# A change to a kernel

A Trainium2 kernel in raw Bass for eight cores. Each change is traced through the code before it is run; then its result is given, and at the end why.

## The inputs

From the reference program:

~~~python
D_MODEL = 1024
BATCH = 16
SEQ = 2048
DEPTH = 1
D_RNN = D_MODEL
H_R = 16
DH_R = D_RNN // H_R
RG_C = 8.0
CONV_W = 4
D_M = D_MODEL
H_M = 4
DH_M = D_M // H_M
CHUNK = 128
IN_SIZES = [D_RNN, D_RNN, D_M, D_M, D_M, H_M, H_M, D_MODEL, D_MODEL]
D_IN = sum(IN_SIZES)
EPS = 1e-6
def setup_inputs(seed: int = 0) -> dict:
    key = jax.random.key(seed)
    ks = jax.random.split(key, 24)
    L = DEPTH
    nrm = lambda k, shape, scale: jax.random.normal(k, shape, jnp.float32) * scale
    u = jax.random.uniform(ks[9], (L, D_RNN), jnp.float32, minval=0.9, maxval=0.999)
    s = u ** (1.0 / RG_C)
    rg_lambda = jnp.log(s) - jnp.log1p(-s)
    ml_b_f = jnp.broadcast_to(jnp.linspace(3.0, 6.0, H_M, dtype=jnp.float32), (L, H_M)) + nrm(ks[16], (L, H_M), 0.01)
    return {
        "x": nrm(ks[0], (BATCH, SEQ, D_MODEL), 1.0),
        "g_pre": 1.0 + nrm(ks[1], (L, D_MODEL), 0.05),
        "w_in": nrm(ks[2], (L, D_MODEL, D_IN), D_MODEL ** -0.5),
        "rg_conv_w": nrm(ks[3], (L, CONV_W, D_RNN), CONV_W ** -0.5),
        "rg_conv_b": nrm(ks[4], (L, D_RNN), 0.02),
        "rg_w_a": nrm(ks[5], (L, H_R, DH_R, DH_R), DH_R ** -0.5),
        "rg_b_a": nrm(ks[6], (L, D_RNN), 0.02),
        "rg_w_x": nrm(ks[7], (L, H_R, DH_R, DH_R), DH_R ** -0.5),
        "rg_b_x": nrm(ks[8], (L, D_RNN), 0.02),
        "rg_lambda": rg_lambda,
        "ml_conv_w": nrm(ks[10], (L, CONV_W, D_M), CONV_W ** -0.5),
        "ml_conv_b": nrm(ks[11], (L, D_M), 0.02),
        "ml_w_q": nrm(ks[12], (L, H_M, DH_M, DH_M), DH_M ** -0.5),
        "ml_w_k": nrm(ks[13], (L, H_M, DH_M, DH_M), DH_M ** -0.5),
        "ml_w_v": nrm(ks[14], (L, H_M, DH_M, DH_M), DH_M ** -0.5),
        "ml_b_i": nrm(ks[15], (L, H_M), 0.1),
        "ml_b_f": ml_b_f,
        "ml_norm_g": 1.0 + nrm(ks[17], (L, D_M), 0.05),
        "ml_skip": 1.0 + nrm(ks[18], (L, D_M), 0.05),
        "w_branch_r": nrm(ks[19], (L, D_RNN, D_MODEL), D_RNN ** -0.5),
        "w_branch_m": nrm(ks[20], (L, D_M, D_MODEL), D_M ** -0.5),
        "w_out": nrm(ks[21], (L, D_MODEL, D_MODEL), D_MODEL ** -0.5),
        "g_post": 1.0 + nrm(ks[22], (L, D_MODEL), 0.05),
    }
~~~

## The kernel

This version passes the check below. Parts that the changes do not touch are left out, as marked.

~~~python
import numpy as np
from contextlib import ExitStack
import concourse.bass as bass
import concourse.mybir as mybir
from concourse.bass_utils import run_bass_kernel_spmd
F32 = mybir.dt.float32
BF16 = mybir.dt.bfloat16
ALU = mybir.AluOpType
AF = mybir.ActivationFunctionType
D = 1024
KC = 8
T = 512
NSUB = 4
H = 4
EPS = 1e-6
NRING = 14
NYR = 14
NYM = 14
MATS = ("rx", "rz", "mx", "mz", "mo", "gr", "gm", "br", "bm", "wo")
PV_GPRE, PV_RCB, PV_RBA, PV_RBX, PV_LAM, PV_MCB, PV_MNG, PV_MSK = range(8)
PV_RCW = 8
PV_MCW = 12
NPV = 16
class Queue:
    def __init__(self, eng, ride):
        self.eng = eng
        self.ride = ride
        self.passed = {}
        self.held = None
    def wait_ge(self, sem, value):
        if value <= 0 or self.passed.get(sem.name, 0) >= value:
            return
        self.passed[sem.name] = value
        if self.held is not None:
            self.eng.wait_ge(*self.held)
        self.held = (sem, value)
        if not self.ride:
            self.stand()
    def stand(self):
        if self.held is not None:
            self.eng.wait_ge(*self.held)
            self.held = None
    def on(self, inst):
        if self.held is not None:
            inst._wait_ge(*self.held)
            self.held = None
        return inst
    def act(self, out, in_, func, **kw):
        if "accum_out" in kw:
            self.stand()
        return self.on(self.eng.activation(out, in_, func, **kw))
    def tt(self, out, a, b, op):
        return self.on(self.eng.tensor_tensor(out, a, b, op))
    def ts(self, out, a, s1, s2, op0, op1=None):
        if s2 is None:
            return self.on(self.eng.tensor_scalar(out, a, s1, None, op0))
        return self.on(self.eng.tensor_scalar(out, a, s1, s2, op0, op1))
    def stt(self, out, a, s, b, op0, op1):
        return self.on(self.eng.scalar_tensor_tensor(out, a, s, b, op0, op1))
    def scan(self, out, d0, d1, init, op0, op1):
        return self.on(self.eng.tensor_tensor_scan(out, d0, d1, init, op0, op1))
    def cp(self, out, in_):
        return self.on(self.eng.tensor_copy(out, in_))
    def memset(self, ap, val):
        return self.on(self.eng.memset(ap, val))
    def dma(self, out, in_, **kw):
        self.stand()
        return self.eng.dma_start(out=out, in_=in_, **kw)
def units_of(step, t, i, s):
    if step in ("MX", "MZ", "RX", "RZ"):
        return (step.lower(), 2 * i + s, 1)
    if step == "MO" and s == 0:
        return ("mo", 2 * i, 2)
    if step in ("GR", "GM", "BR", "BM"):
        return (step.lower(), i, 1)
    if step == "WO" and i % 2 == 0:
        return ("wo", 4 * s, 4)
    return None
def gap_steps(t, h, NT):
    gaps = [[] for _ in range(10)]
    if h == 3 and t < NT - 1:
        gaps[1] += [("GA", t + 1, 0, 0)]
    if t > 0:
        merge = [(k, t - 1, d, 0) for d in range(KC) for k in ("GM", "GR", "BM", "BR")]
        counts = ((2, 0, 2, 2, 2, 0, 0, 1, 1, 2), (2, 1, 1, 2, 1, 0, 0, 0, 0, 1),
                  (2, 1, 1, 2, 2, 0, 0, 0, 0, 1), (0, 1, 1, 1, 0, 0, 0, 0, 0, 0))
        done = sum(sum(c) for c in counts[:h])
        for gap, n in zip(gaps, counts[h]):
            for _ in range(n):
                gap.append(merge[done])
                done += 1
    if h in (1, 2) and t < NT - 1:
# ... lines 93 to 111 left out
        gaps[6] += [("MX", n, i, 1)]
        gaps[7] += [("RX", n, i, 0)]
        gaps[8] += [("RX", n, i, 1)]
    if h == 3 and t > 0:
        p = t - 1
        for s in range(NSUB):
            gaps[4 + s] += [("WO", p, s, 0), ("WO", p, s, 1), ("WM", p, s, 0)]
            gaps[5 + s] += [("WY", p, s, 0)]
    return gaps
def period(t, h, prev, gaps):
    if prev:
        yield ("E0", *prev, 0)
    yield ("CV", t, h, 0)
    if prev:
# ... lines 126 to 160 left out
    yield ("VV", t, h, 0)
    yield from gaps[3]
    yield ("MO", t, h, 0)
    yield ("KB", t, h, 1)
    yield ("VV", t, h, 1)
    yield ("RA", t, h, 0)
    yield from gaps[4]
    yield ("MO", t, h, 1)
    yield ("LC", t, h, 0)
    yield ("L0", t, h, 0)
    yield from gaps[5]
    for s in range(1, NSUB):
        yield ("LC", t, h, s)
        yield ("L0", t, h, s)
        yield ("L2", t, h, s - 1)
# ... lines 176 to 178 left out
    yield ("RS", t, h, 0)
    yield ("L2", t, h, 3)
    yield from gaps[9]
    if t == 0 and h < 3:
        yield ("QW", t, h + 1, 0)
def steps(NT):
    yield ("X1", 0, 0, 0)
    for s in range(NSUB):
        if s < NSUB - 1:
            yield ("X1", 0, 0, s + 1)
        yield ("X2", 0, 0, s)
        yield ("X3", 0, 0, s)
    yield ("DM", -1, 3, 0)
    yield ("DR", -1, 3, 0)
    yield ("GA", 0, 0, 0)
    yield ("MX", 0, 0, 0)
    yield ("MX", 0, 0, 1)
    yield ("GB", 0, 0, 0)
    yield ("RX", 0, 0, 0)
    yield ("GB", 0, 1, 0)
    yield ("RX", 0, 0, 1)
    yield ("GB", 0, 2, 0)
    prev = None
    for t in range(NT):
        for h in range(H):
            yield from period(t, h, prev, gap_steps(t, h, NT))
            prev = (t, h)
    p = NT - 1
    yield ("E0", *prev, 0)
    yield ("GM", p, 0, 0)
    yield ("RB", *prev, 0)
    yield ("E1", *prev, 0)
    yield ("EH", *prev, 0)
    yield ("RB", *prev, 1)
    yield ("RZ", *prev, 0)
    yield ("RY", *prev, 0)
    yield ("ET", *prev, 0)
    yield ("RZ", *prev, 1)
    yield ("RY", *prev, 1)
    yield ("GR", p, 0, 0)
    yield ("BM", p, 0, 0)
    yield ("BR", p, 0, 0)
    for d in range(1, KC):
        for k in ("GM", "GR", "BM", "BR"):
            yield (k, p, d, 0)
    for s in range(NSUB):
        yield ("WO", p, s, 0)
        if s > 0:
            yield ("WY", p, s - 1, 0)
        yield ("WO", p, s, 1)
        yield ("WM", p, s, 0)
    yield ("WY", p, 3, 0)
def build(NSEQ, S):
    NTILE = S // T
    NT = NSEQ * NTILE
    STEPS = list(steps(NT))
    nc = bass.Bass("TRN2", target_bir_lowering=False)
    es = ExitStack()
    def dram(name, shape, dt, kind):
        return nc.dram_tensor(name, list(shape), dt, kind=kind).ap()
    x_d = dram("x", [NSEQ * S, D], F32, "ExternalInput")
    wbig_d = dram("wbig", [40, 2, 128, KC, 128], F32, "ExternalInput")
    wqkv_d = dram("wqkv", [3, 128, 8, 256], F32, "ExternalInput")
    wgate_d = dram("wgate", [2, 128, 8, 128], F32, "ExternalInput")
# ... lines 243 to 248 left out
    out_d = dram("out", [NSEQ * S, D], F32, "ExternalOutput")
    wbf_d = dram("wbf", [40, 2, 128, KC, 128], BF16, "Internal")
    def sb(name, shape, dt=F32):
        return es.enter_context(nc.sbuf_tensor("s_" + name, list(shape), dt))
    ring = sb("ring", [128, NRING, KC, 128], BF16)
    xt = sb("xt", [128, 3, D])
# ... lines 255 to 274 left out
    wv = sb("wv", [128, 8, 256], BF16)
    wa = sb("wa", [128, 8, 128], BF16)
    wx = sb("wx", [128, 8, 128], BF16)
# ... lines 278 to 288 left out
    u32 = sb("u32", [128, 2, T])
# ... lines 290 to 305 left out
    c32 = sb("c32", [128, 2, T])
# ... lines 307 to 322 left out
    trm = sb("trm", [128, 2, T])
    y1 = sb("y1", [128, T])
    yT = sb("yT", [128, KC, T], BF16)
    obuf = sb("obuf", [128, D])
# ... lines 327 to 329 left out
    wqT = yT[:, 0:4, :].rearrange("p a (b c) -> p (a b) c", b=2)
    wkT = yT[:, 4:8, :].rearrange("p a (b c) -> p (a b) c", b=2)
    def gate_rows(t):
        if t == 0:
            return trm[0:4, 0, :], y1[0:4, :], trm[0:4, 1, :]
        return c32[0:4, 0, :], xs[0:4, :].bitcast(F32), c32[0:4, 1, :]
    wif32 = szm[:, 0, 0:64].rearrange("p (a b) -> p a b", b=8)
    ps = es.enter_context(nc.psum_tensor("ps", [128, 8, 512], F32))
    def bank(b):
        return ps[:, b, :]
    def bank_bf(b):
        return ps[:, b, :].bitcast(BF16)
    def sem(name):
        return es.enter_context(nc.semaphore(name))
    ld_const, ld_wif, ld_head0, ld_heads = [sem(n) for n in ("ld_const", "ld_wif", "ld_head0", "ld_heads")]
    ld_ring = [sem("ld_ring%d" % i) for i in range(NRING)]
    st_ring = [sem("st_ring%d" % i) for i in range(NRING)]
    ld_cast = [sem("ld_cast%d" % i) for i in range(NRING)]
    ld_gpost = sem("ld_gpost")
    ld_x = [sem("ld_x0"), sem("ld_x1"), sem("ld_x2"), sem("ld_x3")]
    ld_res = [sem("ld_res0"), sem("ld_res1"), sem("ld_res2")]
    st_out = [sem("st_out0"), sem("st_out1"), sem("st_out2")]
    pe_xT, pe_if, pe_gt, pe_rx, pe_ru, pe_rg, pe_rz = [
        sem(n) for n in ("pe_xT", "pe_if", "pe_gt", "pe_rx", "pe_ru", "pe_rg", "pe_rz")]
    pe_mx, pe_mc, pe_mz, pe_q, pe_qw, pe_kb, pe_vv, pe_mo = [
        sem(n) for n in ("pe_mx", "pe_mc", "pe_mz", "pe_q", "pe_qw", "pe_kb", "pe_vv", "pe_mo")]
    pe_dc, pe_p, pe_hT, pe_gr, pe_br, pe_gm, pe_bm, pe_wo = [
        sem(n) for n in ("pe_dc", "pe_p", "pe_hT", "pe_gr", "pe_br", "pe_gm", "pe_bm", "pe_wo")]
    a_pt, a_ss, a_xs, a_lf, a_ex, a_u, a_ti, a_a, a_sq, a_tz = [
        sem(n) for n in ("a_pt", "a_ss", "a_xs", "a_lf", "a_ex", "a_u", "a_ti", "a_a", "a_sq", "a_tz")]
    a_c, a_cb, a_mz, a_q, a_v, a_to, a_C, a_hn, a_tf, a_ss2 = [
        sem(n) for n in ("a_c", "a_cb", "a_mz", "a_q", "a_v", "a_to", "a_C", "a_hn", "a_tf", "a_ss2")]
    v_set, v_xnT, v_gst, v_g, v_gx, v_rh, v_wt, v_rxb, v_u, v_b, v_hs, v_hh, v_yr = [
        sem(n) for n in ("v_set", "v_xnT", "v_gst", "v_g", "v_gx", "v_rh", "v_wt", "v_rxb", "v_u", "v_b",
                         "v_hs", "v_hh", "v_yr")]
    v_mxb, v_qw, v_kb, v_wn, v_sm, v_C, v_hm, v_den, v_bn, v_mv, v_ep, v_nm, v_t1, v_ym = [
        sem(n) for n in ("v_mxb", "v_qw", "v_kb", "v_wn", "v_sm", "v_C", "v_hm", "v_den", "v_bn", "v_mv", "v_ep", "v_nm",
                         "v_t1", "v_ym")]
    v_y1, v_y2, v_yT, v_ob = [sem(n) for n in ("v_y1", "v_y2", "v_yT", "v_ob")]
    p_set, p_rstd, p_dgR, p_hoR, p_hiR, p_dgM, p_hoM, p_hiM, p_c0, p_h0, p_scm, p_rs, p_ms, p_m2, p_rs2, p_out, p_wif = [
        sem(n) for n in ("p_set", "p_rstd", "p_dgR", "p_hoR", "p_hiR", "p_dgM", "p_hoM", "p_hiM", "p_c0", "p_h0",
                         "p_scm", "p_rs", "p_ms", "p_m2", "p_rs2", "p_out", "p_wif")]
    ROUND = (0, 1, 2, 3, 6)
    BANK_L = (4, 7)
    BANK_DC = 5
    groups = []
    for st, t, i, s in STEPS:
# ... lines 377 to 422 left out
    BANK = {key: ROUND[k % 5] for k, (key, _) in enumerate(groups)}
    EMPTIED = {key: (groups[k - 5][1] if k >= 5 else []) for k, (key, _) in enumerate(groups)}
    def used_up(st, t, i, s):
        g = 4 * t + i
        n = 2 * g + s
        return {"MX": (pe_mx, n + 1), "MZ": (pe_mz, n + 1), "RX": (pe_rx, n + 1), "RZ": (pe_rz, n + 1),
                "MO": (pe_mo, 2 * g + 2), "GR": (pe_gr, 8 * t + i + 1), "GM": (pe_gm, 8 * t + i + 1),
                "BR": (pe_br, 8 * t + i + 1), "BM": (pe_bm, 8 * t + i + 1),
                "WO": (pe_wo, 8 * t + 2 * (i + 1) + s + 1)}[st]
    LAST_STEP = {(st, t, i, s): x for x, (st, t, i, s) in enumerate(STEPS)}
    SLOT, LOADED, LOADS_AT, STORES_AT, STORED, STORE_STEP = {}, {}, {}, {}, {}, {}
    pos, at = 0, -1
# ... lines 435 to 438 left out
    for x, (st, t, i, s) in enumerate(STEPS):
# ... lines 440 to 448 left out
        waits = [[] for _ in range(w)]
# ... lines 450 to 474 left out
        for k in range(w):
            where = when[k] + 4 if first and when[k] >= 0 else when[k]
            assert where < x
            LOADS_AT.setdefault((where, first), []).append((st, t, i, s, k, waits[k]))
    def slot_of(st, t, i, s):
        if st == "MO":
            s = 0
        elif st == "WO":
            i -= i % 2
        return SLOT[st, t, i, s]
    def loaded(st, t, i, s):
        if st == "MO":
            s = 0
        elif st == "WO":
            i -= i % 2
        return LOADED[st, t, i, s]
    def dsc(t, h, s):
        return dlt[:, t % 2, s * 4 + h:s * 4 + h + 1]
    def x_rows(k):
        if k < 4:
            return (xt[:, k, :] if k < 3 else obuf[:]), ld_x[k], 16
        return xt[:, 0, :], ld_x[0], 16 * (k - 2)
    def res_rows(k):
        t, s = divmod(k, 4)
        return ((1, 2 * t), (2, t), (0, t), (1, 2 * t + 1))[s]
    def yr_slot(t, c):
        return (KC * t + c) % NYR
    def ym_slot(t, c):
        return (KC * t + c) % NYM
    def tensor_program(eng):
        q = Queue(eng, True)
        def mm(out, lhsT, rhs, start, stop):
            return q.on(eng.matmul(out, lhsT, rhs, start=start, stop=stop))
        def empty_bank(*key):
            for sem_, value in EMPTIED[key]:
                q.wait_ge(sem_, value)
            return bank(BANK[key])
        def proj(out, st, t, i, s, rhs):
            q.wait_ge(*loaded(st, t, i, s))
            w = ring[:, slot_of(st, t, i, s)]
            for k in range(KC):
                inst = mm(out, w[:, k, :], rhs(k), k == 0, k == KC - 1)
            return inst
        for st, t, i, s in STEPS:
# ... lines 519 to 523 left out
            def xn(k, t=t):
                return xnT[:, t % 3, k, :]
            if st == "X3":
                q.wait_ge(v_set, 1)
                q.wait_ge(a_xs, 4 * t + s + 1)
                empty_bank("xT", t, s)
                b = bank_bf(BANK["xT", t, s])
# ... lines 531 to 560 left out
                    inst = mm(b, dgM[:, s, jj, :], mxb[:, s, jj:jj + T], jj == 0, jj == 3)
                inst.then_inc(pe_mc, 1)
            elif st == "MZ":
                proj(empty_bank("mz", n), st, t, i, s, xn).then_inc(pe_mz, 1)
            elif st == "QW":
                q.wait_ge(ld_head0, 80)
                q.wait_ge(ld_heads, 80 if i > 0 else 0)
                for e in range(2):
                    b = empty_bank("qw", 2 * g + e)
                    for kc in range(2):
                        inst = mm(b[:, 0:256], wqT[:, i * 2 + kc, e * 128:(e + 1) * 128], wkT[:, i * 2 + kc, :],
                                  kc == 0, kc == 1)
                    inst.then_inc(pe_qw, 1)
# ... lines 574 to 677 left out
    def scalar_program(eng):
# ... lines 679 to 683 left out
        for st, t, i, s in STEPS:
# ... lines 685 to 744 left out
            elif st == "MO":
                q.wait_ge(pe_mo, n + 1)
                q.wait_ge(v_bn, 4 * g)
                q.act(to_[:, 2 * s:2 * s + 2, :].rearrange("p a b -> p (a b)"), bank(BANK["mo", n]), AF.Tanh,
                      scale=0.5).then_inc(a_to, 1)
            elif st == "LC":
                par = s % 2
# ... lines 752 to 759 left out
                q.wait_ge(v_wt, 2 * t + 2)
                q.act(Cbf[:, par, :, 0:257], Cst[:, hc, :, 0:257], AF.Copy, scale=dsc(t, i, s)).then_inc(a_C, 1)
            elif st == "EH":
                q.wait_ge(v_nm, g + 1)
                q.wait_ge(pe_hT, g)
                for s2 in range(NSUB):
                    q.act(hn[:, s2, :], to_[:, s2, :], AF.Identity, bias=nmr[:, s2:s2 + 1],
                          scale=rs4[:, s2:s2 + 1]).then_inc(a_hn, 1)
            elif st == "RC":
                q.wait_ge(pe_ru, n + 1)
                q.wait_ge(pe_rg, 2 * (n - 1))
                q.act(ubf[:, s, :], bank(BANK["ru", n]), AF.Identity, bias=pv[:, PV_RCB, c:c + 1]).then_inc(a_u, 1)
                q.wait_ge(v_b, n - 1)
                q.act(u32[:, s, :], bank(BANK["ru", n]), AF.Identity, bias=pv[:, PV_RCB, c:c + 1]).then_inc(a_u, 1)
            elif st == "RG":
                q.wait_ge(pe_rg, 2 * n + 1)
                q.act(tr[:, s, :], bank(BANK["ra", n]), AF.Tanh, bias=hba[:, c:c + 1], scale=0.5).then_inc(a_ti, 1)
                q.wait_ge(pe_rg, 2 * n + 2)
                q.wait_ge(v_yr, n - 1)
                q.act(ti[:, s, :], bank(BANK["ri", n]), AF.Tanh, bias=hbx[:, c:c + 1], scale=0.5).then_inc(a_ti, 1)
            elif st == "RE":
                q.wait_ge(a_ti, 2 * n + 1)
                q.wait_ge(v_hs, 2 * n - 3)
                q.act(a_t[:, s, :], tr[:, s, :], AF.Exp, bias=cvh[:, c:c + 1], scale=cvh[:, c:c + 1]).then_inc(a_a, 1)
                q.act(a2s[:, s, :], tr[:, s, :], AF.Exp, bias=cv1[:, c:c + 1], scale=cv1[:, c:c + 1]).then_inc(a_a, 1)
            elif st == "RS":
                for p in range(2):
                    q.wait_ge(a_a, 2 * (2 * g + p) + 2)
                    q.act(a2s[:, p, :], a2s[:, p, :], AF.Sqrt, bias=1.0, scale=-1.0).then_inc(a_sq, 1)
            elif st == "RZ":
                q.wait_ge(pe_rz, n + 1)
                q.wait_ge(v_yr, n - 1)
                q.act(tz[:, s, :], bank(BANK["rz", n]), AF.Tanh, scale=0.5).then_inc(a_tz, 1)
            elif st == "GM":
                q.wait_ge(pe_gm, 8 * t + i + 1)
                q.wait_ge(pe_gt, 2)
                q.wait_ge(v_y1, 8 * t + i)
                q.act(trm[:, 0, :], bank(BANK["gm", t, i]), AF.Tanh, scale=0.5).then_inc(a_tf, 1)
            elif st == "GR":
                q.wait_ge(pe_gr, 8 * t + i + 1)
                q.wait_ge(v_yT, 8 * t + i)
                q.act(trm[:, 1, :], bank(BANK["gr", t, i]), AF.Tanh, scale=0.5).then_inc(a_tf, 1)
            elif st == "WO":
                m = 8 * t + 2 * i + s
                q.wait_ge(pe_wo, m + 1)
                q.wait_ge(p_m2, 2 * (4 * t + i - 1))
                q.wait_ge(a_ss2, m)
                q.act(junk[:], bank(BANK["wo", t, i, s]), AF.Square,
                      accum_out=ss2[:, i % 2, s:s + 1]).then_inc(a_ss2, 1)
    def vector_program(eng):
        q = Queue(eng, True)
        q.wait_ge(ld_const, 64)
        q.cp(ident[:], ident32[:]).then_inc(v_set, 1)
        for c in range(4):
# ... lines 814 to 821 left out
        for st, t, i, s in STEPS:
# ... lines 823 to 828 left out
            if st == "X3":
                q.wait_ge(pe_xT, 4 * t + s + 1)
                q.wait_ge(pe_gr, 8 * (t - 2))
                q.tt(xnT[:, t % 3, :, s * 128:(s + 1) * 128], bank_bf(BANK["xT", t, s]).rearrange("p (k t) -> p k t", k=KC),
                     pv[:, PV_GPRE, :].unsqueeze(2).to_broadcast([128, KC, 128]), ALU.mult).then_inc(v_xnT, 1)
            elif st == "GB" and i == 0:
                if tl == 0:
# ... lines 836 to 847 left out
                q.cp(Bc[:], g_B[:, T - 1:T]).then_inc(v_g, 1)
                q.tt(g_A, g_A, g_B, ALU.subtract).then_inc(v_g, 1)
            elif st == "GB" and i == 1:
                q.wait_ge(v_g, 8 * t + 3)
# ... lines 852 to 925 left out
            elif st == "E0":
# ... lines 927 to 930 left out
                q.wait_ge(v_mv, 4 * g + 4)
                q.stt(epsv[:], epsv[:], 4.0 * EPS, mv[:, :, 1], ALU.mult, ALU.add).then_inc(v_ep, 1)
            elif st == "E1":
                q.wait_ge(p_rs, g + 1)
                q.wait_ge(a_hn, 4 * g)
                q.stt(nmr[:], mv[:, :, 0], -1.0, rs4[:], ALU.mult, ALU.mult).then_inc(v_nm, 1)
            elif st == "ET":
                b = bank_bf(BANK["hT", g])
                for e in range(2):
                    m = 2 * g + e
                    ce = 2 * i + e
                    q.wait_ge(pe_hT, g + 1)
                    q.wait_ge(p_scm, m + 1)
                    q.stt(scm[:, e, :], b[:, e * 512:(e + 1) * 512], pv[:, PV_MNG, ce:ce + 1], scm[:, e, :],
                          ALU.mult, ALU.add).then_inc(v_t1, 1)
                    q.wait_ge(v_t1, m + 1)
                    q.wait_ge(a_mz, m + 1)
                    q.wait_ge(pe_bm, 8 * ((8 * t + ce - NYM) // 8) + 8)
                    q.tt(ymT[:, ym_slot(t, ce), :], scm[:, e, :], szm[:, e, :], ALU.mult).then_inc(v_ym, 1)
            elif st == "RA":
                for p in range(2):
                    m = 2 * g + p
                    q.wait_ge(a_ti, 2 * m + 2)
                    q.wait_ge(a_u, 2 * m + 2)
                    q.stt(u32[:, p, :], ti[:, p, :], 1.0, u32[:, p, :], ALU.add, ALU.mult).then_inc(v_u, 1)
            elif st == "RB":
                q.wait_ge(a_sq, n + 1)
                q.wait_ge(v_u, n + 1)
                q.tt(a2s[:, s, :], a2s[:, s, :], u32[:, s, :], ALU.mult).then_inc(v_b, 1)
                q.wait_ge(v_b, n + 1)
                q.wait_ge(a_a, 2 * n + 2)
                if tl == 0:
# ... lines 963 to 965 left out
                q.wait_ge(v_yr, n - 1)
                q.scan(ti[:, s, :], a_t[:, s, :], a2s[:, s, :], hst[:, c:c + 1], ALU.mult, ALU.add).then_inc(v_hs, 1)
                q.wait_ge(v_hs, 2 * n + 1)
                q.cp(hst[:, c:c + 1], ti[:, s, T - 1:T]).then_inc(v_hs, 1)
            elif st == "RY":
                q.wait_ge(a_tz, n + 1)
                q.wait_ge(v_hs, 2 * n + 2)
                q.stt(ti[:, s, :], bank(BANK["rz", n]), 0.25, ti[:, s, :], ALU.mult, ALU.mult).then_inc(v_hh, 1)
                q.wait_ge(v_hh, n + 1)
                q.wait_ge(pe_br, 8 * ((8 * t + c - NYR) // 8) + 8)
                q.stt(yrT[:, yr_slot(t, c), :], tz[:, s, :], 1.0, ti[:, s, :], ALU.add, ALU.mult).then_inc(v_yr, 1)
            elif st == "BM":
                m = 8 * t + i
                q.wait_ge(pe_bm, m + 1)
                q.wait_ge(a_tf, 16 * t + 2 * i + 1)
                q.wait_ge(v_yT, m)
                q.stt(y1[:], trm[:, 0, :], 1.0, bank(BANK["bm", t, i]), ALU.add, ALU.mult).then_inc(v_y1, 1)
            elif st == "BR":
                m = 8 * t + i
                q.wait_ge(pe_br, m + 1)
                q.wait_ge(a_tf, 16 * t + 2 * i + 2)
                q.stt(trm[:, 1, :], trm[:, 1, :], 1.0, bank(BANK["br", t, i]), ALU.add, ALU.mult).then_inc(v_y2, 1)
                q.wait_ge(v_y1, m + 1)
                q.wait_ge(v_y2, m + 1)
                q.wait_ge(pe_wo, 8 * t)
                q.tt(yT[:, i, :], y1[:], trm[:, 1, :], ALU.add).then_inc(v_yT, 1)
            elif st == "WY":
                k = 4 * t + i
                osl = i % 2
                q.wait_ge(ld_gpost, 16)
                q.wait_ge(p_rs2, k + 1)
                q.wait_ge(p_out, k)
                for hf in range(2):
                    q.stt(obuf[:, hf * 512:(hf + 1) * 512], bank(BANK["wo", t, i, hf]), rs2[:, osl:osl + 1],
                          gpost_bc[:, hf * 512:(hf + 1) * 512], ALU.mult, ALU.mult).then_inc(v_ob, 1)
    def gpsimd_program(eng):
        q = Queue(eng, True)
        def first_weights(st, t, i, s, k, waits):
            kind, c, w = units_of(st, t, i, s)
            for sem_, value in waits:
                q.wait_ge(sem_, value)
            slot = SLOT[st, t, i, s]
            pair, half = divmod(c + k, 2)
            q.dma(ring[:, slot + k], wbig_d[4 * MATS.index(kind) + pair, half],
                  max_dma_last_dim=4096).then_inc(ld_cast[slot], 16)
        q.memset(wif[:], 0.0).then_inc(p_set, 1)
        q.memset(ones4[:], 1.0)
        q.memset(one1[:], 1.0)
        q.memset(neghalf[:], -0.5)
        q.memset(hst[:], 0.0).then_inc(p_h0, 1)
        q.memset(wva[:], 0.0).then_inc(p_set, 1)
        ahead = LOADS_AT[-1, True]
        q.wait_ge(p_set, 2)
        for x, (st, t, i, s) in enumerate(STEPS):
            g = 4 * t + i
            seq, tl = divmod(t, NTILE)
            for ld in LOADS_AT.get((x, True), []):
                first_weights(*ld)
            if st == "X1":
                k = 4 * t + s
                q.wait_ge(a_ss, k + 1)
                q.ts(ms[:, s:s + 1], ss[:, s:s + 1], 1.0 / D, EPS, ALU.mult, ALU.add).then_inc(p_ms, 1)
                q.wait_ge(p_ms, k + 1)
                q.wait_ge(a_xs, k - 3)
                q.tt(rstd[:, s:s + 1], ms[:, s:s + 1], neghalf[:, 0:1], ALU.pow).then_inc(p_rstd, 1)
                if k == 0:
                    q.wait_ge(ld_x[1], 16)
                if k < 2:
                    for ld in ahead[2 * k:2 * k + 2]:
                        first_weights(*ld)
                elif k == 2:
                    q.wait_ge(p_set, 1)
                    q.wait_ge(ld_wif, 16)
                    q.cp(wif[:, :, 0:4], wif32[:, :, 0:4]).then_inc(p_wif, 1)
                    q.cp(wif[:, :, 32:36], wif32[:, :, 4:8]).then_inc(p_wif, 1)
                elif k == 3:
                    small = ((wqT, wqkv_d[0]), (wkT, wqkv_d[1]), (wv[:], wqkv_d[2]), (wa[:], wgate_d[0]),
                             (wx[:], wgate_d[1]))
                    for dst, src in small:
                        q.dma(dst[:, 0:2], src[:, 0:2]).then_inc(ld_head0, 16)
                    for ld in ahead[4:10]:
                        first_weights(*ld)
                    for dst, src in small:
                        q.dma(dst[:, 2:8], src[:, 2:8], max_dma_last_dim=4096).then_inc(ld_heads, 16)
                    for ld in ahead[10:]:
                        first_weights(*ld)
            elif st in ("DM", "DR"):
                buf, hist, dg, row0 = (mxb, hisM, dgM, PV_MCW) if st == "DM" else (rxb, hisR, dgR, PV_RCW)
                v_in, pec, p_ho, p_hi, p_dg = ((v_mxb, pe_mc, p_hoM, p_hiM, p_dgM) if st == "DM" else
                                               (v_rxb, pe_ru, p_hoR, p_hiR, p_dgR))
                if g >= 0:
# ... lines 1057 to 1060 left out
                if gn == 4 * NT:
                    continue
                q.wait_ge(ld_const, 64)
                for e in range(2):
                    q.wait_ge(pec, 2 * gn + e - 1)
                    if (gn // 4) % NTILE == 0:
                        q.memset(buf[:, e, 0:3], 0.0).then_inc(p_hi, 1)
                    else:
                        q.wait_ge(p_ho, 2 * (gn - 4) + e + 1)
                        q.cp(buf[:, e, 0:3], hist[:, 2 * (gn % 4) + e, :]).then_inc(p_hi, 1)
                q.wait_ge(v_set, 1)
                for e in range(2):
                    for jj in range(4):
                        inst = q.ts(dg[:, e, jj, :], ident[:], pv[:, row0 + jj, 2 * (gn % 4) + e:2 * (gn % 4) + e + 1],
                                    0.0, ALU.mult, ALU.add)
                    inst.then_inc(p_dg, 1)
                if st == "DM" and (gn // 4) % NTILE == 0:
                    q.wait_ge(v_C, 2 * (4 * (gn - 4) + 4))
                    q.wait_ge(a_C, 4 * (gn - 4) + 4)
                    q.memset(Cst[:, gn % 4, :, :], 0.0).then_inc(p_c0, 1)
            elif st == "SC":
                for e in range(2):
                    m = 2 * g + e
                    ce = 2 * i + e
                    q.wait_ge(a_c, m + 1)
                    q.wait_ge(v_ym, m - 1)
                    q.ts(scm[:, e, :], c32[:, e, :], pv[:, PV_MSK, ce:ce + 1], 0.0, ALU.mult, ALU.add).then_inc(p_scm, 1)
            elif st == "E0":
                q.wait_ge(v_ep, 2 * g + 2)
                q.wait_ge(v_nm, g)
                q.wait_ge(a_hn, 4 * g)
                q.tt(rs4[:], epsv[:], neghalf[:], ALU.pow).then_inc(p_rs, 1)
            elif st == "RY" and i == 3 and s == 1 and tl == NTILE - 1 and t < NT - 1:
                q.wait_ge(v_hs, 2 * (2 * g + s) + 2)
                q.memset(hst[:], 0.0).then_inc(p_h0, 1)
            elif st == "WM":
                k = 4 * t + i
                osl = i % 2
                q.wait_ge(a_ss2, 2 * k + 2)
                q.tt(ms2[:, osl:osl + 1], ss2[:, osl, 0:1], ss2[:, osl, 1:2], ALU.add).then_inc(p_m2, 1)
                q.wait_ge(p_m2, 2 * k + 1)
                q.ts(ms2[:, osl:osl + 1], ms2[:, osl:osl + 1], 1.0 / D, 4.0 * EPS, ALU.mult, ALU.add).then_inc(p_m2, 1)
                q.wait_ge(p_m2, 2 * k + 2)
                q.wait_ge(v_ob, 2 * k - 2)
                q.tt(rs2[:, osl:osl + 1], ms2[:, osl:osl + 1], neghalf[:, 0:1], ALU.pow).then_inc(p_rs2, 1)
            elif st == "WY":
                k = 4 * t + i
                q.wait_ge(v_ob, 2 * k + 2)
                b, used = res_rows(k)
                q.wait_ge(ld_res[b], 16 * (used + 1))
                q.tt(xt[:, b, :], obuf[:], xt[:, b, :], ALU.add).then_inc(p_out, 1)
    def sync_program(eng):
        q = Queue(eng, False)
        def rows(t, s):
            seq, tl = divmod(t, NTILE)
            r0 = seq * S + tl * T + s * 128
            return slice(r0, r0 + 128)
        def weights(st, t, i, s, k, waits):
            kind, c, w = units_of(st, t, i, s)
            for sem_, value in waits:
                q.wait_ge(sem_, value)
            slot = SLOT[st, t, i, s]
            pair, half = divmod(c + k, 2)
            q.dma(ring[:, slot + k], wbf_d[4 * MATS.index(kind) + pair, half]).then_inc(ld_ring[slot], 16)
        def keep_weights(st, t, i, s):
            kind, c, w = units_of(st, t, i, s)
            slot = SLOT[st, t, i, s]
            q.wait_ge(*LOADED[st, t, i, s])
            for k in range(w):
                pair, half = divmod(c + k, 2)
                q.dma(wbf_d[4 * MATS.index(kind) + pair, half], ring[:, slot + k]).then_inc(st_ring[slot + k], 16)
        def input_rows(k):
            if k < 4 * NT:
                if k >= 4:
                    q.wait_ge(a_xs, k)
                if k >= 8 and k % 4 == 0:
                    q.wait_ge(st_out[0], 16 * (k // 4 - 2))
                xin, ld, value = x_rows(k)
                q.dma(xin, x_d[rows(k // 4, k % 4), :]).then_inc(ld, 16)
        def residual_rows(k):
            if k < 4 * NT:
                b, used = res_rows(k)
                q.wait_ge(a_xs, min(4 * (k // 4 + 3), 4 * NT) if b == 0 else 4)
                q.wait_ge(st_out[b], 16 * used)
                q.dma(xt[:, b, :], x_d[rows(k // 4, k % 4), :]).then_inc(ld_res[b], 16)
        def store_rows(k):
            b = res_rows(k)[0]
            q.wait_ge(p_out, k + 1)
            q.dma(out_d[rows(k // 4, k % 4), :], xt[:, b, :]).then_inc(st_out[b], 16)
        store_at, reload_at = {}, {}
        for x, (st, t, i, s) in enumerate(STEPS):
            if st == "WY":
                store_at.setdefault(min(x + 2, len(STEPS) - 1), []).append(4 * t + i)
                if i != 2:
                    reload_at.setdefault(min(x + 4, len(STEPS) - 1), []).append(4 * t + (3, 5, 0, 4)[i])
                elif t == NT - 2:
                    reload_at.setdefault(min(x + 4, len(STEPS) - 1), []).append(4 * t + 6)
            elif st == "MZ" and i == 3 and s == 1 and t > 0:
                reload_at.setdefault(x, []).append(4 * (t - 1) + 2)
        for dst, src in ((ident32[:], cid_d), (pv[:], pvec_d), (bif[:], bif_d), (maskT[:], cmask_d)):
            q.dma(dst, src).then_inc(ld_const, 16)
        for k in range(4):
            input_rows(k)
        q.dma(wif32, wif_d).then_inc(ld_wif, 16)
        for x, (st, t, i, s) in enumerate(STEPS):
            if st == "X2" and (s < 3 or t == 0) and 4 * t + s >= 3:
                input_rows(4 * t + s + 1)
            elif st == "MZ" and i == 0 and s == 1 and t > 0:
                input_rows(4 * (t + 1))
            elif st == "QW" and i == 0:
                q.dma(gpost_bc[:], gpost_d.partition_broadcast(128)).then_inc(ld_gpost, 16)
            elif st == "QW" and i == 1:
                residual_rows(0)
                residual_rows(1)
            if x in STORES_AT:
                keep_weights(*STORES_AT[x])
            for k in store_at.get(x, []):
                store_rows(k)
            for k in reload_at.get(x, []):
                residual_rows(k)
            for ld in LOADS_AT.get((x, False), []):
                weights(*ld)
        for k in range(NRING):
            q.wait_ge(st_ring[k], 16 * nstore[k])
        q.wait_ge(st_out[0], 16 * NT)
        q.wait_ge(st_out[1], 16 * 2 * NT)
        q.wait_ge(st_out[2], 16 * NT)
    block = es.enter_context(nc.Block())
    @block.tensor
    def _(e):
        tensor_program(e)
    @block.scalar
    def _(e):
        scalar_program(e)
    @block.vector
    def _(e):
        vector_program(e)
    @block.gpsimd
    def _(e):
        gpsimd_program(e)
    @block.sync
    def _(e):
        sync_program(e)
    es.close()
    return nc
def prep_weights(inp):
# ... lines 1207 to 1221 left out
    for n in ("ml_w_q", "ml_w_k", "ml_w_v"):
        W = np.asarray(inp[n][0], f)
        if n != "ml_w_v":
            W = W.transpose(0, 2, 1)
# ... lines 1226 to 1228 left out
    for n in ("rg_w_a", "rg_w_x"):
        W = np.asarray(inp[n][0], f)
        G = np.zeros((128, 8, 128), f)
# ... lines 1232 to 1248 left out
_NC_CACHE = {}
def kernel(**inputs):
    x = np.asarray(inputs["x"], np.float32)
    B, S, _ = x.shape
# ... lines 1253 to 1264 left out
    res = run_bass_kernel_spmd(nc, in_maps, core_ids=list(range(ncores)))
# ... lines 1266 to 1268 left out
~~~

## The check

Each version is built for the chip and then run in the instruction-level simulator with its race detector on. The run must end, and the outputs must be finite and agree with the reference within bounds. A version can fail by a data race, a semaphore race, a deadlock, NaN or inf, wrong values, a read of memory that it has not written, or a refusal by the build. The simulator fills memory that was never written with NaN and refuses most reads of bytes that still belong to an earlier tile.

## Change 1, to the kernel above

~~~diff
--- before.py
+++ after.py
@@ -83,7 +83,7 @@
     if t > 0:
         merge = [(k, t - 1, d, 0) for d in range(KC) for k in ("GM", "GR", "BM", "BR")]
         counts = ((2, 0, 2, 2, 2, 0, 0, 1, 1, 2), (2, 1, 1, 2, 1, 0, 0, 0, 0, 1),
-                  (2, 1, 1, 2, 2, 0, 0, 0, 0, 1), (0, 1, 1, 1, 0, 0, 0, 0, 0, 0))
+                  (2, 1, 1, 2, 2, 0, 0, 0, 0, 2), (0, 1, 1, 0, 0, 0, 0, 0, 0, 0))
         done = sum(sum(c) for c in counts[:h])
         for gap, n in zip(gaps, counts[h]):
             for _ in range(n):
@@ -115,8 +115,9 @@
     if h == 3 and t > 0:
         p = t - 1
         for s in range(NSUB):
-            gaps[4 + s] += [("WO", p, s, 0), ("WO", p, s, 1), ("WM", p, s, 0)]
-            gaps[5 + s] += [("WY", p, s, 0)]
+            at = (3, 4, 6, 7)[s]
+            gaps[at] += [("WO", p, s, 0), ("WO", p, s, 1), ("WM", p, s, 0)]
+            gaps[at + 1] += [("WY", p, s, 0)]
     return gaps
 def period(t, h, prev, gaps):
     if prev:
@@ -164,9 +165,9 @@
     yield ("KB", t, h, 1)
     yield ("VV", t, h, 1)
     yield ("RA", t, h, 0)
+    yield ("LC", t, h, 0)
     yield from gaps[4]
     yield ("MO", t, h, 1)
-    yield ("LC", t, h, 0)
     yield ("L0", t, h, 0)
     yield from gaps[5]
     for s in range(1, NSUB):
@@ -182,13 +183,13 @@
     if t == 0 and h < 3:
         yield ("QW", t, h + 1, 0)
 def steps(NT):
+    yield ("DM", -1, 3, 0)
     yield ("X1", 0, 0, 0)
     for s in range(NSUB):
         if s < NSUB - 1:
             yield ("X1", 0, 0, s + 1)
         yield ("X2", 0, 0, s)
         yield ("X3", 0, 0, s)
-    yield ("DM", -1, 3, 0)
     yield ("DR", -1, 3, 0)
     yield ("GA", 0, 0, 0)
     yield ("MX", 0, 0, 0)
@@ -208,19 +209,25 @@
     yield ("GM", p, 0, 0)
     yield ("RB", *prev, 0)
     yield ("E1", *prev, 0)
+    yield ("RZ", *prev, 0)
+    yield ("GR", p, 0, 0)
+    yield ("RY", *prev, 0)
     yield ("EH", *prev, 0)
+    yield ("GM", p, 1, 0)
+    yield ("GR", p, 1, 0)
+    yield ("ET", *prev, 0)
     yield ("RB", *prev, 1)
-    yield ("RZ", *prev, 0)
-    yield ("RY", *prev, 0)
-    yield ("ET", *prev, 0)
     yield ("RZ", *prev, 1)
     yield ("RY", *prev, 1)
-    yield ("GR", p, 0, 0)
     yield ("BM", p, 0, 0)
+    yield ("GM", p, 2, 0)
     yield ("BR", p, 0, 0)
-    for d in range(1, KC):
+    yield ("BM", p, 1, 0)
+    yield ("BR", p, 1, 0)
+    for d in range(2, KC):
         for k in ("GM", "GR", "BM", "BR"):
-            yield (k, p, d, 0)
+            if (k, d) != ("GM", 2):
+                yield (k, p, d, 0)
     for s in range(NSUB):
         yield ("WO", p, s, 0)
         if s > 0:
@@ -347,8 +354,8 @@
     ld_cast = [sem("ld_cast%d" % i) for i in range(NRING)]
     ld_gpost = sem("ld_gpost")
     ld_x = [sem("ld_x0"), sem("ld_x1"), sem("ld_x2"), sem("ld_x3")]
-    ld_res = [sem("ld_res0"), sem("ld_res1"), sem("ld_res2")]
-    st_out = [sem("st_out0"), sem("st_out1"), sem("st_out2")]
+    ld_res = [sem("ld_res0"), sem("ld_res1"), sem("ld_res2"), sem("ld_res3")]
+    st_out = [sem("st_out0"), sem("st_out1"), sem("st_out2"), sem("st_out3")]
     pe_xT, pe_if, pe_gt, pe_rx, pe_ru, pe_rg, pe_rz = [
         sem(n) for n in ("pe_xT", "pe_if", "pe_gt", "pe_rx", "pe_ru", "pe_rg", "pe_rz")]
     pe_mx, pe_mc, pe_mz, pe_q, pe_qw, pe_kb, pe_vv, pe_mo = [
@@ -365,7 +372,7 @@
     v_mxb, v_qw, v_kb, v_wn, v_sm, v_C, v_hm, v_den, v_bn, v_mv, v_ep, v_nm, v_t1, v_ym = [
         sem(n) for n in ("v_mxb", "v_qw", "v_kb", "v_wn", "v_sm", "v_C", "v_hm", "v_den", "v_bn", "v_mv", "v_ep", "v_nm",
                          "v_t1", "v_ym")]
-    v_y1, v_y2, v_yT, v_ob = [sem(n) for n in ("v_y1", "v_y2", "v_yT", "v_ob")]
+    v_y1, v_y2, v_yT, v_ob, v_res = [sem(n) for n in ("v_y1", "v_y2", "v_yT", "v_ob", "v_res")]
     p_set, p_rstd, p_dgR, p_hoR, p_hiR, p_dgM, p_hoM, p_hiM, p_c0, p_h0, p_scm, p_rs, p_ms, p_m2, p_rs2, p_out, p_wif = [
         sem(n) for n in ("p_set", "p_rstd", "p_dgR", "p_hoR", "p_hiR", "p_dgM", "p_hoM", "p_hiM", "p_c0", "p_h0",
                          "p_scm", "p_rs", "p_ms", "p_m2", "p_rs2", "p_out", "p_wif")]
@@ -491,12 +498,18 @@
     def dsc(t, h, s):
         return dlt[:, t % 2, s * 4 + h:s * 4 + h + 1]
     def x_rows(k):
-        if k < 4:
-            return (xt[:, k, :] if k < 3 else obuf[:]), ld_x[k], 16
-        return xt[:, 0, :], ld_x[0], 16 * (k - 2)
+        if k < 8:
+            return (xt[:, k % 4, :] if k % 4 < 3 else obuf[:]), ld_x[k % 4], 16 * (k // 4 + 1)
+        return xt[:, 0, :], ld_x[0], 16 * (k - 5)
     def res_rows(k):
+        if k == 4 * NT - 1:
+            return 3, 0
         t, s = divmod(k, 4)
         return ((1, 2 * t), (2, t), (0, t), (1, 2 * t + 1))[s]
+    def res_buf(b):
+        return xt[:, b, :] if b < 3 else u32[:].rearrange("p a b -> p (a b)")
+    def gates_of(t, i):
+        return c32 if t == NT - 1 and i % 2 == 1 else trm
     def yr_slot(t, c):
         return (KC * t + c) % NYR
     def ym_slot(t, c):
@@ -564,7 +577,7 @@
                 proj(empty_bank("mz", n), st, t, i, s, xn).then_inc(pe_mz, 1)
             elif st == "QW":
                 q.wait_ge(ld_head0, 80)
-                q.wait_ge(ld_heads, 80 if i > 0 else 0)
+                q.wait_ge(ld_heads, (0, 80, 160, 160)[i])
                 for e in range(2):
                     b = empty_bank("qw", 2 * g + e)
                     for kc in range(2):
@@ -793,12 +806,16 @@
             elif st == "GM":
                 q.wait_ge(pe_gm, 8 * t + i + 1)
                 q.wait_ge(pe_gt, 2)
-                q.wait_ge(v_y1, 8 * t + i)
-                q.act(trm[:, 0, :], bank(BANK["gm", t, i]), AF.Tanh, scale=0.5).then_inc(a_tf, 1)
+                if t < NT - 1:
+                    q.wait_ge(v_y1, 8 * t + i)
+                else:
+                    q.wait_ge(p_scm, 8 * NT)
+                    q.wait_ge(v_y1, 8 * t + i - 1)
+                q.act(gates_of(t, i)[:, 0, :], bank(BANK["gm", t, i]), AF.Tanh, scale=0.5).then_inc(a_tf, 1)
             elif st == "GR":
                 q.wait_ge(pe_gr, 8 * t + i + 1)
-                q.wait_ge(v_yT, 8 * t + i)
-                q.act(trm[:, 1, :], bank(BANK["gr", t, i]), AF.Tanh, scale=0.5).then_inc(a_tf, 1)
+                q.wait_ge(v_yT, 8 * t + i if t < NT - 1 else 8 * t + i - 1)
+                q.act(gates_of(t, i)[:, 1, :], bank(BANK["gr", t, i]), AF.Tanh, scale=0.5).then_inc(a_tf, 1)
             elif st == "WO":
                 m = 8 * t + 2 * i + s
                 q.wait_ge(pe_wo, m + 1)
@@ -979,25 +996,33 @@
                 q.wait_ge(pe_bm, m + 1)
                 q.wait_ge(a_tf, 16 * t + 2 * i + 1)
                 q.wait_ge(v_yT, m)
-                q.stt(y1[:], trm[:, 0, :], 1.0, bank(BANK["bm", t, i]), ALU.add, ALU.mult).then_inc(v_y1, 1)
+                q.stt(y1[:], gates_of(t, i)[:, 0, :], 1.0, bank(BANK["bm", t, i]), ALU.add, ALU.mult).then_inc(v_y1, 1)
             elif st == "BR":
                 m = 8 * t + i
                 q.wait_ge(pe_br, m + 1)
                 q.wait_ge(a_tf, 16 * t + 2 * i + 2)
-                q.stt(trm[:, 1, :], trm[:, 1, :], 1.0, bank(BANK["br", t, i]), ALU.add, ALU.mult).then_inc(v_y2, 1)
+                gr = gates_of(t, i)[:, 1, :]
+                q.stt(gr, gr, 1.0, bank(BANK["br", t, i]), ALU.add, ALU.mult).then_inc(v_y2, 1)
                 q.wait_ge(v_y1, m + 1)
                 q.wait_ge(v_y2, m + 1)
                 q.wait_ge(pe_wo, 8 * t)
-                q.tt(yT[:, i, :], y1[:], trm[:, 1, :], ALU.add).then_inc(v_yT, 1)
+                q.tt(yT[:, i, :], y1[:], gr, ALU.add).then_inc(v_yT, 1)
             elif st == "WY":
                 k = 4 * t + i
                 osl = i % 2
                 q.wait_ge(ld_gpost, 16)
                 q.wait_ge(p_rs2, k + 1)
-                q.wait_ge(p_out, k)
+                q.wait_ge(p_out, min(k, 4 * NT - 4))
                 for hf in range(2):
+                    q.wait_ge(v_res, 2 * (k - 4 * NT + 4) - 1 + hf if k > 4 * NT - 4 else 0)
                     q.stt(obuf[:, hf * 512:(hf + 1) * 512], bank(BANK["wo", t, i, hf]), rs2[:, osl:osl + 1],
                           gpost_bc[:, hf * 512:(hf + 1) * 512], ALU.mult, ALU.mult).then_inc(v_ob, 1)
+                    if t == NT - 1:
+                        b, used = res_rows(k)
+                        res = res_buf(b)[:, hf * 512:(hf + 1) * 512]
+                        q.wait_ge(ld_res[b], 16 * (used + 1))
+                        q.wait_ge(v_ob, 2 * k + hf + 1)
+                        q.tt(res, obuf[:, hf * 512:(hf + 1) * 512], res, ALU.add).then_inc(v_res, 1)
     def gpsimd_program(eng):
         q = Queue(eng, True)
         def first_weights(st, t, i, s, k, waits):
@@ -1015,6 +1040,7 @@
         q.memset(hst[:], 0.0).then_inc(p_h0, 1)
         q.memset(wva[:], 0.0).then_inc(p_set, 1)
         ahead = LOADS_AT[-1, True]
+        small = ((wqT, wqkv_d[0]), (wkT, wqkv_d[1]), (wv[:], wqkv_d[2]), (wa[:], wgate_d[0]), (wx[:], wgate_d[1]))
         q.wait_ge(p_set, 2)
         for x, (st, t, i, s) in enumerate(STEPS):
             g = 4 * t + i
@@ -1039,15 +1065,9 @@
                     q.cp(wif[:, :, 0:4], wif32[:, :, 0:4]).then_inc(p_wif, 1)
                     q.cp(wif[:, :, 32:36], wif32[:, :, 4:8]).then_inc(p_wif, 1)
                 elif k == 3:
-                    small = ((wqT, wqkv_d[0]), (wkT, wqkv_d[1]), (wv[:], wqkv_d[2]), (wa[:], wgate_d[0]),
-                             (wx[:], wgate_d[1]))
                     for dst, src in small:
                         q.dma(dst[:, 0:2], src[:, 0:2]).then_inc(ld_head0, 16)
                     for ld in ahead[4:10]:
-                        first_weights(*ld)
-                    for dst, src in small:
-                        q.dma(dst[:, 2:8], src[:, 2:8], max_dma_last_dim=4096).then_inc(ld_heads, 16)
-                    for ld in ahead[10:]:
                         first_weights(*ld)
             elif st in ("DM", "DR"):
                 buf, hist, dg, row0 = (mxb, hisM, dgM, PV_MCW) if st == "DM" else (rxb, hisR, dgR, PV_RCW)
@@ -1078,6 +1098,14 @@
                     q.wait_ge(v_C, 2 * (4 * (gn - 4) + 4))
                     q.wait_ge(a_C, 4 * (gn - 4) + 4)
                     q.memset(Cst[:, gn % 4, :, :], 0.0).then_inc(p_c0, 1)
+                if st == "DR" and gn == 0:
+                    for ld in ahead[10:]:
+                        first_weights(*ld)
+                    for dst, src in small:
+                        q.dma(dst[:, 2:4], src[:, 2:4]).then_inc(ld_heads, 16)
+                elif st == "DM" and gn == 1:
+                    for dst, src in small:
+                        q.dma(dst[:, 4:8], src[:, 4:8], max_dma_last_dim=4096).then_inc(ld_heads, 16)
             elif st == "SC":
                 for e in range(2):
                     m = 2 * g + e
@@ -1103,7 +1131,7 @@
                 q.wait_ge(p_m2, 2 * k + 2)
                 q.wait_ge(v_ob, 2 * k - 2)
                 q.tt(rs2[:, osl:osl + 1], ms2[:, osl:osl + 1], neghalf[:, 0:1], ALU.pow).then_inc(p_rs2, 1)
-            elif st == "WY":
+            elif st == "WY" and t < NT - 1:
                 k = 4 * t + i
                 q.wait_ge(v_ob, 2 * k + 2)
                 b, used = res_rows(k)
@@ -1132,7 +1160,7 @@
         def input_rows(k):
             if k < 4 * NT:
                 if k >= 4:
-                    q.wait_ge(a_xs, k)
+                    q.wait_ge(a_xs, k if k >= 8 else k - 3)
                 if k >= 8 and k % 4 == 0:
                     q.wait_ge(st_out[0], 16 * (k // 4 - 2))
                 xin, ld, value = x_rows(k)
@@ -1140,36 +1168,49 @@
         def residual_rows(k):
             if k < 4 * NT:
                 b, used = res_rows(k)
-                q.wait_ge(a_xs, min(4 * (k // 4 + 3), 4 * NT) if b == 0 else 4)
+                q.wait_ge(a_xs, min(4 * (k // 4 + 3), 4 * NT) if b == 0 else 8)
+                q.wait_ge(v_b, 8 * NT if b == 3 else 0)
                 q.wait_ge(st_out[b], 16 * used)
-                q.dma(xt[:, b, :], x_d[rows(k // 4, k % 4), :]).then_inc(ld_res[b], 16)
+                q.dma(res_buf(b), x_d[rows(k // 4, k % 4), :]).then_inc(ld_res[b], 16)
         def store_rows(k):
             b = res_rows(k)[0]
+            if k >= 4 * NT - 4:
+                for hf in range(2):
+                    q.wait_ge(v_res, 2 * (k - 4 * NT + 4) + hf + 1)
+                    q.dma(out_d[rows(k // 4, k % 4), hf * 512:(hf + 1) * 512],
+                          res_buf(b)[:, hf * 512:(hf + 1) * 512]).then_inc(st_out[b], 16)
+                return
             q.wait_ge(p_out, k + 1)
             q.dma(out_d[rows(k // 4, k % 4), :], xt[:, b, :]).then_inc(st_out[b], 16)
         store_at, reload_at = {}, {}
         for x, (st, t, i, s) in enumerate(STEPS):
             if st == "WY":
                 store_at.setdefault(min(x + 2, len(STEPS) - 1), []).append(4 * t + i)
-                if i != 2:
+                if i != 2 and (t, i) != (NT - 1, 0):
                     reload_at.setdefault(min(x + 4, len(STEPS) - 1), []).append(4 * t + (3, 5, 0, 4)[i])
                 elif t == NT - 2:
                     reload_at.setdefault(min(x + 4, len(STEPS) - 1), []).append(4 * t + 6)
+            elif st == "GM" and t == NT - 1 and i == 3:
+                reload_at.setdefault(x, []).append(4 * NT - 1)
             elif st == "MZ" and i == 3 and s == 1 and t > 0:
                 reload_at.setdefault(x, []).append(4 * (t - 1) + 2)
+        input_rows(0)
         for dst, src in ((ident32[:], cid_d), (pv[:], pvec_d), (bif[:], bif_d), (maskT[:], cmask_d)):
             q.dma(dst, src).then_inc(ld_const, 16)
-        for k in range(4):
+        for k in range(1, 4):
             input_rows(k)
         q.dma(wif32, wif_d).then_inc(ld_wif, 16)
         for x, (st, t, i, s) in enumerate(STEPS):
-            if st == "X2" and (s < 3 or t == 0) and 4 * t + s >= 3:
+            if st == "X2" and s < 3 and t > 1:
                 input_rows(4 * t + s + 1)
+            elif st == "MZ" and t == 0 and i < 2 and s == 1:
+                input_rows(4 + 2 * i)
+                input_rows(5 + 2 * i)
             elif st == "MZ" and i == 0 and s == 1 and t > 0:
                 input_rows(4 * (t + 1))
-            elif st == "QW" and i == 0:
+            elif st == "MZ" and t == 0 and i == 2 and s == 1:
                 q.dma(gpost_bc[:], gpost_d.partition_broadcast(128)).then_inc(ld_gpost, 16)
-            elif st == "QW" and i == 1:
+            elif st == "MZ" and t == 0 and i == 3 and s == 1:
                 residual_rows(0)
                 residual_rows(1)
             if x in STORES_AT:
@@ -1182,9 +1223,10 @@
                 weights(*ld)
         for k in range(NRING):
             q.wait_ge(st_ring[k], 16 * nstore[k])
-        q.wait_ge(st_out[0], 16 * NT)
+        q.wait_ge(st_out[0], 16 * (NT + 1))
         q.wait_ge(st_out[1], 16 * 2 * NT)
-        q.wait_ge(st_out[2], 16 * NT)
+        q.wait_ge(st_out[2], 16 * (NT + 1))
+        q.wait_ge(st_out[3], 32)
     block = es.enter_context(nc.Block())
     @block.tensor
     def _(e):
~~~

### Trace

1. Hunks in order.
   - `counts`: one merge step moves from h=3 gap 3 to h=2 gap 9.
   - WO/WM go to gaps 3, 4, 6, 7 and WY to the following gap.
   - `LC(t,h,0)` precedes gap 4 and the second MO.
   - The first DM leads the step list; the tail is reordered.
   - New semaphores: `ld_res3`, `st_out3`, `v_res`.
   - `x_rows`, `res_rows`, `res_buf`, `gates_of`: rows 4..7 rotate over `xt` and `obuf`; the last residual row lives in `u32`; odd gates of the last tile live in `c32`.
   - QW waits `ld_heads` at 0, 80, 160, 160.
   - GM, GR, BM, BR use `gates_of`; the last tile's WY adds the residual on the vector engine.
   - GPSIMD splits the `small` loads into `[0:2]`, `[2:4]`, `[4:8]`.
   - Sync: new input, residual, store and final-wait schedule.

2. Merge counts: 12 + 8 + 10 + 2 = 32 = 8 x 4. The last two merges stand in gaps 1 and 2 of h=3, ahead of the first WO in gap 3. WY(0) enters gap 4 ahead of WO(1), WY(1) gap 5, WY(2) gap 7 ahead of WO(3), WY(3) gap 8. The list has ten gaps.

3. LC earlier: the visible scalar waits are `v_wt` 2t+2 and omitted ones (752 to 759). It follows KB, VV and RA of that head as before; only gap 4 and the second MO are crossed. Lines in `period` and `scalar_program` are left out, so nothing more is claimed.

4. DM at the head: gn=0, so GPSIMD waits `ld_const` 64 and `v_set` 1. Sync issues the constants at once and vector copies `ident` first, so neither waits on GPSIMD's X1. No cycle.

5. Tail: does a counting semaphore change meaning? `a_tf` order on scalar is GM0, GR0, GM1, GR1, GM2, GR2, GM3, which still matches 16t+2i+1 and 16t+2i+2. PSUM banks go round five. If hT is taken at ET, the order is GM0, RZ0, GR0, GM1, GR1, hT, RZ1, BM0, GM2, BR0, BM1, BR1, GR2. hT follows GM0's tanh, RZ1 follows RY0, BM0 follows GR0's tanh, BM1 follows ET, BR1 follows RY1, and GR2 follows BM0. Every release is earlier in the list.

6. Gates in `c32`: GM waits `p_scm` 8*NT, and SC's largest increment is m+1 = 2(4NT-1)+2 = 8NT, so SC's reads have finished. For i=2, `trm` was last read by BM0 and BR0; the waits `v_y1` 8t+1 and `v_yT` 8t+1 cover both. For i=0 the wait is 8t-1, yet BM(p-1,7) counts 8t. Is that one short? Scalar has already passed `pe_wo` for tile p-1 in period (p,3). That product consumes all eight `yT` chunks, which come after those reads, so the order holds through the data chain; the tensor wait itself is left out.

7. Input rows: k=4 waits `a_xs` 1, k=7 waits 4, exactly the previous reader of each slot. `ld_x[0]` counts 16 (k=0), 32 (k=4), 48 (k=8), and 16*(8-5) = 48. Row 9 is loaded at X2(2,0), wait 9. Row 7 in `obuf` is consumed by `a_xs` 8, and vector passes X3(1,3) before the first WY. Residual rows 0 and 1 wait `a_xs` 8, after rows 5 and 6 in `xt` 1 and 2.

8. Last tile WY: first row waits `p_out` 4NT-4. Row j waits `v_res` 2j-1 for half 0 and 2j for half 1; row j-1 posted these counts after reading the same half. `ld_res[1]` for row 4p is 16(2p+1), which matches 2p earlier loads. `u32` is loaded after `v_b` 8NT, the final RB. Shape 2 x 512 = 1024 matches one row.

9. Stores: each last-tile row is two DMAs. Final values: bank 0 is (NT-1)+2 = NT+1, bank 1 is 2(NT-1)+2 = 2NT, bank 2 is NT+1, bank 3 is 2. Only the full totals are waited on after the split stores, so sharing a semaphore there does not matter.

10. `small` loads. At DR gn=0: `q.dma(dst[:, 2:4], src[:, 2:4]).then_inc(ld_heads, 16)`, five DMAs, 80 in total. At DM gn=1: `q.dma(dst[:, 4:8], ...).then_inc(ld_heads, 16)`, five more on the same semaphore, 160. Tensor QW(0,1) waits `ld_heads` 80 and reads `wqT`/`wkT` chunks 2 and 3. Can the second five raise the count before the first five land?

11. What stands between them on GPSIMD? DM gn=1 shows `ld_const` 64, `pec` 2*gn+e-1 (`pe_mc` 1 and 2), `v_set`, and four omitted lines. `pe_mc` 2 comes from head 0's convolution. Head 0's QW waits `ld_head0` 80 and `ld_heads` 0, so head 0 need not have waited for the `[2:4]` loads. No printed wait of GPSIMD depends on `ld_heads`.

12. Is DM(0,0) after QW(0,1)? The tail has no DM and the code handles `gn == 4 * NT`, so DM belongs to its own head's period; QW(0,1) is the final yield of period (0,0). GPSIMD therefore may issue the second group before tensor reaches the 80 wait. Even on one queue, the Trainium skill's DMA page says engines finish independently and that two DMAs in flight sharing a semaphore let a later one's increments fill an earlier one's count. Ten DMAs can be in flight when 80 is reached, with a `[2:4]` share still missing.

13. Does the 160 wait suffer? No, it is the complete total. `ld_head0` has one group and one total, 80. The old code also waited `ld_heads` only at its total, 80; the intermediate value is new.

14. Weighing: the tail and its gate buffers close by counts; the residual path closes too. The open place is the intermediate wait `ld_heads` 80, which increments of either group can meet. Stale chunks on a bad schedule would be a consequence, but the ambiguous wait itself is what the race detector should meet first. The remaining doubt is an omitted ordering line in GPSIMD's DM branch. The forecast is a semaphore race.

Verdict before the run: it fails with a semaphore race (chance of passing: 13 in 100).

### Result

The version failed with a semaphore race.

~~~text
SemaphoreRace: PE (I-311) waits for semaphore $103 ld_heads >= 80, which can be met by Pool (I-15601) (incremented it to 16), Pool (I-15602) (incremented it to 32), Pool (I-15603) (incremented it to 48), Pool (I-15604) (incremented it to 64), Pool (I-15605) (incremented it to 80) and also by Pool (I-15636) (incremented it to 96), Pool (I-15637) (incremented it to 112), Pool (I-15638) (incremented it to 128), Pool (I-15639) (incremented it to 144), Pool (I-15640) (incremented it to 160): on hardware the wait may pass after either.
~~~

## Trying a fix

Steps 10 to 12 found this fault: PE (I-311) is the `ld_heads >= 80` wait; Pool (I-15601) to (I-15605) are the `[2:4]` loads, and (I-15636) to (I-15640), reaching 160, the `[4:8]` loads. Pool must see 80 before issuing the latter; this needs no new semaphore.

~~~diff
--- before.py
+++ after.py
@@ -1105,4 +1105,5 @@
                         q.dma(dst[:, 2:4], src[:, 2:4]).then_inc(ld_heads, 16)
                 elif st == "DM" and gn == 1:
+                    q.wait_ge(ld_heads, 80)
                     for dst, src in small:
                         q.dma(dst[:, 4:8], src[:, 4:8], max_dma_last_dim=4096).then_inc(ld_heads, 16)
~~~

Pool's wait at 80 can be met only by the first five loads, since the second five are issued after it. Their increments are then ordered after those that the tensor wait counts, so it is unambiguous; 160 stays the full total. The first five loads need nothing later on Pool, so no cycle appears. The risk left is another fault in the tail, the `c32` gates or the `u32` residual, which this early race hid; the printed counts there close. Chance of passing: 80 in 100.

The patched version passed the check.

The run confirms that ordering the second group of loads after the first cures the fault (the patched version was not run on a chip). The patch gives up the overlap of the two groups and holds Pool's later work too. "Pool must see 80" is too strong: a semaphore of its own for the `[2:4]` loads, at their `then_inc(ld_heads, 16)`, would also do, if QW waited for 80 on it from head 1 on and for 80 on `ld_heads` from head 2 on.

## Why change 1 failed

By the Trainium skill's DMA page, DMAs in flight on one semaphore can fill each other's counts, so a wait below the full total is sound only if the later increments are ordered after the wait or after the increments it counts. In the passing kernel the wait of 80 was the full total of one group.

A chip could be harmed: the engines finish independently, so 80 may be reached with part of `wqT[:, 2:4]` or `wkT[:, 2:4]` not landed, and the matmuls would read stale weights (not run).

The trace in hindsight. The forecast before the change was run was right. Steps 10 to 12 decided it, and they hold, as does step 13's remark that the intermediate value of `ld_heads` is new.

Steps 3, 6 and 11 leaned on left-out lines and said so; step 5's bank for hT was an assumption ("If hT is taken at ET"). The result settles the doubt of step 14, an unseen ordering line in the DM branch: none kept the second group's increments away from the wait. The patched version keeps the tail, gates and residual stores, and it passed with them.

To carry over. When one group of DMA loads is split into several on the same semaphore, check every wait below the full total: unless the later group is issued only after the earlier has landed, or only after that wait has passed, each group needs its own semaphore or the wait has to be for the full total.
